# A change to a kernel

A Trainium2 kernel in raw Bass. Each change is traced through the code before it is run; then its result is given, and at the end why.

## The inputs

From the reference program:

~~~python
D_MODEL = 1024
BATCH = 1
SEQ = 512
DEPTH = 1
HEAD_DIM = 64
N_HEADS_SB = 8
N_HEADS_DIL = 8
D_SB = N_HEADS_SB * HEAD_DIM
D_DIL = N_HEADS_DIL * HEAD_DIM
D_MIX = D_SB + D_DIL
D_FF = 2816
DIL_CONFIGS = ((128, 1), (512, 4), (2048, 16))
BLOCK = 128
N_BUCKETS = 32
MAX_DISTANCE = 2048
N_MOD = 9
EPS = 1e-6
NEG_INF = -1e30
kernel_name = 'hybrid_stickbreak_dilated_macaron_adaln'
_drawn_inputs = setup_inputs
def setup_inputs(seed: int = 0) -> dict:
    key = jax.random.key(seed)
    ks = jax.random.split(key, 20)
    f32 = jnp.float32
    def nrm(k, shape, scale):
        return jax.random.normal(k, shape, f32) * scale
    def gain(k, shape):
        return 1.0 + 0.05 * jax.random.normal(k, shape, f32)
    L, D = DEPTH, D_MODEL
    return {
        'x': nrm(ks[0], (BATCH, SEQ, D), 1.0),
        'c': nrm(ks[1], (BATCH, D), 1.0),
        'w_ada': nrm(ks[2], (L, D, N_MOD * D), 0.5 * D ** -0.5),
        'b_ada': nrm(ks[3], (L, N_MOD * D), 0.02),
        'g_ffn1': gain(ks[4], (L, D)),
        'w1_gate': nrm(ks[5], (L, D, D_FF), D ** -0.5),
        'w1_up': nrm(ks[6], (L, D, D_FF), D ** -0.5),
        'w1_down': nrm(ks[7], (L, D_FF, D), D_FF ** -0.5),
        'g_mix': gain(ks[8], (L, D)),
        'w_in': nrm(ks[9], (L, D, 3 * D_MIX), D ** -0.5),
        'g_sb_out': gain(ks[10], (L, N_HEADS_SB, HEAD_DIM)),
        'g_dil_out': gain(ks[11], (L, N_HEADS_DIL, HEAD_DIM)),
        'w_out': nrm(ks[12], (L, D_MIX, D), D_MIX ** -0.5),
        'rel_bias': nrm(ks[13], (N_BUCKETS, N_HEADS_DIL), 0.5),
        'g_ffn2': gain(ks[14], (L, D)),
        'w2_gate': nrm(ks[15], (L, D, D_FF), D ** -0.5),
        'w2_up': nrm(ks[16], (L, D, D_FF), D ** -0.5),
        'w2_down': nrm(ks[17], (L, D_FF, D), D_FF ** -0.5),
        'g_final': gain(ks[18], (D,)),
    }
def setup_inputs(seed=0):
    import zlib
    import numpy as np
    out = dict(_drawn_inputs(seed))
    spreads = {}
    factors = {'g_ffn1': 7.683, 'g_mix': 3.881, 'g_sb_out': 26.643, 'g_dil_out': 26.973, 'g_ffn2': 7.951}
    for name, (base, spread) in spreads.items():
        noise = np.random.default_rng([zlib.crc32(name.encode()), seed]).standard_normal(out[name].shape)
        drawn = base * np.exp(spread * noise) if base else spread * noise
        out[name] = jnp.asarray(drawn.astype(out[name].dtype))
    for name, factor in factors.items():
        out[name] = (out[name] * factor).astype(out[name].dtype)
    return out
~~~

## The kernel

This version passes the check below. Parts that the changes do not touch are left out, as marked.

~~~python
import numpy as np
import concourse.bass as bass
from concourse import mybir
from contextlib import ExitStack
SEQ, D, D_FF, DH = 512, 1024, 2816, 64
P = 128
KC = D // P
FC = D_FF // P
NB = SEQ // P
PAIRS = 8
N_SB = 4
D_GRP = 512
# ... lines 13 to 16 left out
ADA_FIRST, ADA_COLS = 8, 256
ADA_BLOCKS = 9 * D // ADA_COLS
ARENA = 2 * FC * SEQ
SLOT = 2048
def build(nc, x, c, w_ada, b_ada, g_ffn1, w1_gate, w1_up, w1_down, g_mix, w_in, g_sb_out, g_dil_out, w_out,
# ... lines 22 to 25 left out
    ds = bass.ds
    ctx = ExitStack()
    with ctx:
        def sb(name, shape, dt=f32):
            return ctx.enter_context(nc.sbuf_tensor(name, shape, dt))
        def sem(name):
            return ctx.enter_context(nc.semaphore(name))
        xT = sb("xT", [P, KC * SEQ])
        hh = sb("hh", [P, KC, SEQ], f32r)
        hl = sb("hl", [P, KC, SEQ], f32r)
        w_raw = sb("w_raw", [P, 2 * SLOT])
# ... lines 37 to 47 stand in the diff
        hgate = sb("hgate", [P, 3 * KC])
        csil = sb("csil", [P, KC])
        eps = sb("eps", [P, 2])
# ... lines 51 to 56 left out
        def place(name, shape, dt=f32):
            size = 4 * int(np.prod(shape[1:]))
            assert at[0] + size <= 4 * ARENA
# ... lines 60 to 68 stand in the diff
        guh = place("guh", [P, FC * SEQ], f32r)
        gul = place("gul", [P, FC * SEQ], f32r)
# ... lines 71 to 74 left out
        kh, kl = place("kh", [P, SEQ], f32r), place("kl", [P, SEQ], f32r)
        vsb = place("vsb", [P, SEQ])
        vph = place("vph", [P, NB, 3, DH], f32r)
        vpl = place("vpl", [P, NB, 3, DH], f32r)
# ... lines 79 to 84 stand in the diff
        gut = [tmp[:, 2, :], tmp[:, 3, :]]
        ssum = tmp[:, 4, :]
        adaf = ada[:, :, :].rearrange("p t n -> p (t n)")
        tbl = [adaf[:, SEQ * n:SEQ * n + SEQ] for n in range(2)]
        ident_r, ntri, nones, negm = (maskr[:, n, :] for n in range(4))
        ps = ctx.enter_context(nc.psum_tensor("ps", [P, 8, SEQ], f32))
# ... lines 91 to 96 stand in the diff
                    (ap[:, 512:1280].rearrange("p (b n) -> p b n", b=2), ps[:, b0 + 1:b0 + 3, 0:384])]
        OFF = [0, 512, 896, 1152]
        PB = [(0, 0), (1, 0), (2, 0), (2, 256)]
        WID = [SEQ - P * j for j in range(NB)]
        by_token = bank(B_P).rearrange("p (b e n) -> p b e n", b=NB, e=2)
        s_vec, s_masks, s_x, s_oneh, s_rel1, s_ones = (sem(n) for n in ("s_vec", "s_masks", "s_x", "s_oneh", "s_rel1", "s_ones"))
        s_maskr, s_vect, s_vecs, s_csil, s_eps = (sem(n) for n in ("s_maskr", "s_vect", "s_vecs", "s_csil", "s_eps"))
# ... lines 104 to 111 stand in the diff
                               loaded=sem(f"s_loaded_{name}"), his=sem(f"s_hi_{name}"),
                               split=sem(f"s_split_{name}"))
        s_sq, s_ssum, s_stat, s_ln, s_rstd = (sem(n) for n in ("s_sq", "s_ssum", "s_stat", "s_ln", "s_rstd"))
        s_t, s_h, s_hh, s_hl = (sem(n) for n in ("s_t", "s_h", "s_hh", "s_hl"))
        s_gate, s_sil, s_up, s_gu, s_guh, s_gul = (sem(n) for n in ("s_gate", "s_sil", "s_up", "s_gu", "s_guh", "s_gul"))
        s_half, s_y, s_xn = sem("s_half"), sem("s_y"), sem("s_xn")
        s_pq, s_qh, s_qr, s_pk, s_kh, s_kr = (sem(n) for n in ("s_pq", "s_qh", "s_qr", "s_pk", "s_kh", "s_kr"))
        s_pv, s_vsb, s_vt, s_vh, s_vr, s_vz = (sem(n) for n in ("s_pv", "s_vsb", "s_vt", "s_vh", "s_vr", "s_vz"))
        s_s, s_abs, s_e, s_l, s_sp, s_sph, s_spl = (sem(n) for n in ("s_s", "s_abs", "s_e", "s_l", "s_sp", "s_sph", "s_spl"))
        s_tr, s_w, s_wh, s_wlo = (sem(n) for n in ("s_tr", "s_w", "s_wh", "s_wlo"))
        s_avh = sem("s_avh")
        s_tbl = [sem("s_tbl0"), sem("s_tbl1")]
# ... lines 124 to 135 stand in the diff
            return xT[:, SEQ * ch:SEQ * ch + SEQ]
        def part(t, n):
            return t[:, OFF[n]:OFF[n] + WID[n]]
        block = ctx.enter_context(nc.Block())
# ... lines 140 to 164 stand in the diff
            sp.wait_ge(slots["A"]["split"], N_OUT + 1)
            sp.wait_ge(slots["B"]["split"], N_OUT + 1)
            with sp.Fori(0, N_SB) as p:
                for j, name in enumerate("qkv"):
                    load(name, p, wi[:, :, ds(p * P + j * D_GRP, P)])
            def load_table(h):
# ... lines 171 to 177 stand in the diff
                for j, name in enumerate("qkv"):
                    lo_col = (p - N_SB) * P + (j + 3) * D_GRP
                    load(name, p, wi[:, :, lo_col:lo_col + P])
                if p > N_SB:
                    for h in (2 * p, 2 * p + 1):
                        sp.wait_ge(s_nm, h - H0 - 1)
                        load_table(h)
            for name in "qkv":
                sp.wait_ge(slots[name]["split"], PAIRS + 1)
            wo = w_out[0].rearrange("(t p) n -> p t n", p=P)
# ... lines 188 to 227 stand in the diff
            with pool.Fori(0, N_SB) as p:
                for r in range(2):
                    h = 2 * p + r
                    pool.wait_ge(s_sp, h + 1)
                    pool.wait_ge(s_tr, h + 1)
# ... lines 233 to 241 stand in the diff
            def hi(name, n):
                s = slots[name]
                act.wait_ge(s["loaded"], 16 * n + 16)
                fn(s["hi"], s["raw"], ACT.Copy).then_inc(s["his"], 1)
            parts = [(b_ada[0].rearrange("(r n) -> r n", n=P), 0, 72), (c[0].rearrange("(r n) -> r n", n=P), 72, 8),
                     (g_ffn1[0].rearrange("(r n) -> r n", n=P), 80, 8), (g_mix[0].rearrange("(r n) -> r n", n=P), 88, 8),
                     (g_ffn2[0].rearrange("(r n) -> r n", n=P), 96, 8), (g_final.rearrange("(r n) -> r n", n=P), 104, 8),
                     (g_sb_out[0].rearrange("(a b) n -> a (b n)", b=2), 112, 4),
# ... lines 250 to 269 stand in the diff
            act.wait_ge(s_brow, 1)
            fn(brow[0:8, 0:512], ps[0:8, 2, :], ACT.Copy).then_inc(s_browc, 1)
# ... lines 272 to 303 stand in the diff
                        fn(sil[r], bank(r), ACT.Silu).then_inc(s_sil, 1)
                    hi("A", n0 + i + 1)
# ... lines 306 to 317 stand in the diff
                down(6, 0, False)
                down(7, 1, True)
            hi("A", N_FFN1)
            ffn(0, N_FFN1, N_DOWN1)
# ... lines 322 to 333 stand in the diff
                act.wait_ge(s_abs, h + 1)
                fn(E[r][:], E[r][:], ACT.Exp, scale=-1.0).then_inc(s_e, 1)
                act.wait_ge(s_e, h + 1)
                fn(E[r][:], E[r][:], ACT.Ln, bias=eps[:, 1:2]).then_inc(s_l, 1)
# ... lines 338 to 345 left out
            def dil_exp(h, r):
                act.wait_ge(s_nm, h - H0 + 1)
                for n in range(NB):
                    last = fn(part(E[r], n), part(E[r], n), ACT.Exp, bias=stats[:, r, 1, n:n + 1],
                              accum_out=stats[:, r, 2, n:n + 1])
# ... lines 351 to 366 left out
            def mix_pair(p, dil, proj):
# ... lines 368 to 382 left out
                if proj:
                    evac_v(p + 1)
                head_out(p)
            nc.scalar.preload_act_table_set("natural_log_exp_and_others")
# ... lines 387 to 409 stand in the diff
                act.wait_ge(s_ft, ch + 1)
                fn(o_nat[:, :, P * ch:P * ch + P], bank(ch % 2).rearrange("p (b n) -> p b n", b=NB),
                   ACT.Copy).then_inc(s_fo, 1)
        @block.vector
        def _(dve):
            tt, stt = nc.vector.tensor_tensor, nc.vector.scalar_tensor_tensor
            def lo(name, n):
                s = slots[name]
                dve.wait_ge(s["his"], n + 1)
                tt(s["lo"], s["raw"], s["hi"].bitcast(f32), ALU.subtract).then_inc(s["split"], 1)
            for s in slots.values():
                dve.sem_inc(s["split"], 1)
            dve.sem_inc(s_xn, 2)
            dve.sem_inc(s_gu, 2)
# ... lines 424 to 447 stand in the diff
                tt(mod[:, ds(o, 2)], ps[:, B_MOD, col:col + 2], vecs[:, ds(o, 2)], ALU.add).then_inc(s_modv, 1)
            def amplitude(k, count):
                stt(amp[:, KC * k:KC * k + KC], mod[:, 24 * k + 8:24 * k + 16], 1.0, vecs[:, 80 + 8 * k:88 + 8 * k],
                    ALU.add, ALU.mult).then_inc(s_amp, 1)
                dve.wait_ge(s_amp, count)
            def gate_of(k, factor, count):
                nc.vector.tensor_scalar(hgate[:, KC * k:KC * k + KC], mod[:, 24 * k + 16:24 * k + 24], factor, None,
                                        ALU.mult).then_inc(s_amp, 1)
                dve.wait_ge(s_amp, count)
            def modulated(k):
                dve.wait_ge(s_rstd, k + 1)
                def h_lo(ch):
# ... lines 460 to 465 stand in the diff
                                            mod[:, 24 * k + ch:24 * k + ch + 1], ALU.mult, ALU.add).then_inc(s_h, 1)
# ... lines 467 to 469 left out
                nc.vector.memset(ssum, 0.0).then_inc(s_ssum, 1)
            def residual(y, ch, b, k, g):
                dve.wait_ge(s_y, y + 1)
                xs = xT[:, ds(ch * SEQ, SEQ)]
# ... lines 474 to 487 stand in the diff
                        tt(gut[r], sil[r], bank(2 + r), ALU.mult).then_inc(s_gu, 1)
# ... lines 489 to 517 stand in the diff
            def stick_abs(h, r):
# ... lines 519 to 530 left out
            def dil_scores(h, r):
# ... lines 532 to 534 left out
                for n in range(NB):
                    b, o = PB[n]
                    last = nc.vector.tensor_tensor_reduce(
                        out=part(E[r], n), in0=ps[:, B_Z[r] + b, o:o + WID[n]], in1=tbl[r][:, P * n:SEQ],
                        scale=1.0, scalar=-3.0e38, op0=ALU.add, op1=ALU.max, accum_out=stats[:, r, 0, n:n + 1])
# ... lines 540 to 560 left out
            def mix_pair(p, dil, proj):
# ... lines 562 to 583 left out
                    v_lo(p + 1)
# ... lines 585 to 595 stand in the diff
            with dve.Fori(N_SB, PAIRS - 1) as p:
# ... lines 597 to 613 stand in the diff
                if ch >= 2:
                    dve.wait_ge(s_ft, ch - 1)
                stt(sil[ch % 2], X(ch), vecs[:, 104 + ch:105 + ch], ssum, ALU.mult, ALU.mult).then_inc(s_fy, 1)
        @block.tensor
        def _(pe):
            mm = nc.tensor.matmul
            def product(dst, w_h, w_l, a_h, a_l, start, stop):
                mm(dst, w_h, a_h, start=start, stop=False, skip_group_check=True)
                mm(dst, w_h, a_l, start=False, stop=False, skip_group_check=True)
                return mm(dst, w_l, a_h, start=False, stop=stop, skip_group_check=True)
            def tile(name, t, cols, col):
                s = slots[name]
                o = t * cols + col
# ... lines 627 to 636 stand in the diff
                    pe.wait_ge(s_xev, ch - 1)
                for b in range(NB):
                    last = nc.tensor.transpose(ps[:, ch % 2, P * b:P * b + P], x_nat[:, b, P * ch:P * ch + P], ident[:])
                last.then_inc(s_xt, 1)
# ... lines 641 to 706 stand in the diff
            def values_by_token(p):
                pe.wait_ge(s_vsb, p + 1)
# ... lines 709 to 755 left out
            def mix_pair(p, dil, proj):
# ... lines 757 to 774 left out
                if proj:
# ... lines 776 to 785 stand in the diff
            with pe.Fori(N_SB, PAIRS - 1) as p:
                mix_pair(p, True, True)
            mix_pair(PAIRS - 1, True, False)
            pe.wait_ge(s_ol, PAIRS)
            with pe.Fori(0, 2) as i:
                for r in range(4):
                    name = "AABB"[r]
                    pe.wait_ge(slots[name]["split"], N_OUT + i + 2)
                    pe.wait_ge(s_xn, 4 * i + r + Y_OUT + 1)
                    for k in range(KC):
                        w_h, w_l = tile(name, k, 256, P * (r % 2))
                        o = SEQ * k
# ... lines 798 to 805 stand in the diff
                pe.wait_ge(s_fy, ch + 1)
# ... lines 807 to 813 left out
def _shape_constants():
    import math
    k, q = np.arange(P)[:, None], np.arange(P)[None, :]
    masks = np.stack([
# ... lines 818 to 850 left out
~~~

## The check

Each version is built for the chip and then run in the instruction-level simulator with its race detector on. The run must end, and the outputs must be finite and agree with the reference within bounds. A version can fail by a data race, a semaphore race, a deadlock, NaN or inf, wrong values, a read of memory that it has not written, or a refusal by the build. The simulator fills memory that was never written with NaN and refuses most reads of bytes that still belong to an earlier tile.

## Change 1, to the kernel above

~~~diff
--- before.py
+++ after.py
@@ -37,11 +37,11 @@
         w_hi = sb("w_hi", [P, 2 * SLOT], f32r)
         w_lo = sb("w_lo", [P, 2 * SLOT], f32r)
         ada = sb("ada", [P, 8, ADA_COLS])
+        ada_acc = sb("ada_acc", [P, 2, ADA_COLS])
+        sumsq = sb("sumsq", [P, NB])
         tmp = sb("tmp", [P, 5, SEQ])
         ident = sb("ident", [P, P])
-        halves = sb("halves", [P, P])
         ones = sb("ones", [P, P])
-        maskr = sb("maskr", [P, 4, P], f32r)
         vecs = sb("vecs", [P, 120])
         mod = sb("mod", [P, 72])
         amp = sb("amp", [P, 3 * KC])
@@ -60,9 +60,10 @@
             at[0] += size
             return nc.alloc_sbuf_tensor_at(name, shape, dt, offset=arena_at + at[0] - size)
         x_nat = place("x_nat", [P, NB, D])
-        ada0 = [place(f"ada0_{b}", [P, 8, ADA_COLS]) for b in range(ADA_FIRST)]
+        ada0 = [place(f"ada0_{b}", [P, 8, 2, P]) for b in range(ADA_FIRST)]
         rows = place("rows", [P, P])
-        maskf = place("maskf", [P, 5, P])
+        maskf = place("maskf", [P, P])
+        diag = place("diag", [P, 2, P])
         oneh = place("oneh", [P, ROW])
         brow = place("brow", [P, ROW])
         at[0] = 0
@@ -79,6 +80,9 @@
         E = [place("E0", [P, PACK]), place("E1", [P, PACK])]
         sph, spl = place("sph", [P, PACK], f32r), place("spl", [P, PACK], f32r)
         wth, wtl = place("wth", [P, PACK], f32r), place("wtl", [P, PACK], f32r)
+        maskm = place("maskm", [P, 5, P])
+        maskr = place("maskr", [P, 4, P], f32r)
+        halves = maskm[:, 4, :]
         at[0] = 0
         o_nat = place("o_nat", [P, NB, D])
         sil = [tmp[:, 0, :], tmp[:, 1, :]]
@@ -91,6 +95,7 @@
         def bank(n):
             return ps[:, n, :]
         B_Y, B_MOD, B_ST = (4, 5), 6, 7
+        B_MOD0 = (4, 5, 6)
         B_Z, B_O, B_P = (0, 3), 6, 7
         def two(ap, b0):
             return [(ap[:, 0:512], bank(b0)),
@@ -104,8 +109,10 @@
         s_xt, s_xev, s_brow, s_browc, s_browd = (sem(n) for n in ("s_xt", "s_xev", "s_brow", "s_browc", "s_browd"))
         s_ada0 = [sem(f"s_ada0_{n}") for n in range(ADA_FIRST)]
         s_sump, s_sumv, s_mod0, s_modv0, s_amp = (sem(n) for n in ("s_sump", "s_sumv", "s_mod0", "s_modv0", "s_amp"))
-        s_adal, s_adac, s_adap, s_adam, s_modv = (sem(n) for n in ("s_adal", "s_adac", "s_adap", "s_adam", "s_modv"))
-        s_adav = sem("s_adav")
+        s_adal = [sem("s_adal0"), sem("s_adal1")]
+        s_adah, s_adac, s_adap, s_adam, s_modv = (sem(n) for n in ("s_adah", "s_adac", "s_adap", "s_adam", "s_modv"))
+        s_adax, s_adav, s_amp0 = sem("s_adax"), sem("s_adav"), sem("s_amp0")
+        s_sumsq, s_diag, s_bcast = sem("s_sumsq"), sem("s_diag"), sem("s_bcast")
         slots = {}
         for name, o, n in (("A", 0, SLOT), ("B", SLOT, SLOT), ("q", 0, 1024), ("k", 1024, 1024), ("v", 2048, 1024)):
             slots[name] = dict(raw=w_raw[:, o:o + n], hi=w_hi[:, o:o + n], lo=w_lo[:, o:o + n],
@@ -124,12 +131,12 @@
         s_zt, s_nm, s_ex, s_rd, s_pn = (sem(n) for n in ("s_zt", "s_nm", "s_ex", "s_rd", "s_pn"))
         s_osq, s_ost, s_oln, s_ors, s_ot, s_oh, s_ol = (
             sem(n) for n in ("s_osq", "s_ost", "s_oln", "s_ors", "s_ot", "s_oh", "s_ol"))
-        s_copies = sem("s_copies")
+        s_copies, s_ident = sem("s_copies"), sem("s_ident")
         s_fy, s_ft, s_fo, s_out = sem("s_fy"), sem("s_ft"), sem("s_fo"), sem("s_out")
         N_FFN1, N_DOWN1, N_OUT, N_FFN2, N_DOWN2 = 0, 11, 19, 21, 32
         GB, DB = FC // 2, KC
-        ADA_LOOP = 2 * GB
-        ADA_OUT = ADA_BLOCKS - ADA_FIRST - ADA_LOOP
+        ADA_LOOP = ADA_BLOCKS - ADA_FIRST
+        ADA_DOWN = ADA_LOOP - 2 * GB
         H0 = 2 * N_SB
         Y_OUT, Y_FFN2 = KC, 2 * KC
         def X(ch):
@@ -140,25 +147,51 @@
         @block.sync
         def _(sp):
             wv = w_ada[0].rearrange("(t p) n -> p t n", p=P)
-            for b in range(ADA_FIRST):
-                sp.dma_start(ada0[b][:], wv[:, :, b * ADA_COLS:(b + 1) * ADA_COLS]).then_inc(s_ada0[b], 16)
+            def load_first(b):
+                for m in range(2):
+                    sp.dma_start(ada0[b][:, :, m, :], wv[:, :, m * D + P * b:m * D + P * b + P]).then_inc(s_ada0[b], 16)
+            def load_ada(n):
+                for e, free in enumerate((s_adah, s_adap)):
+                    sp.wait_ge(free, n + 1)
+                    sp.dma_start(ada[:, 4 * e:4 * e + 4, :], wv[:, 4 * e:4 * e + 4, ds((n + ADA_FIRST) * ADA_COLS, ADA_COLS)]
+                                 ).then_inc(s_adal[e], 16)
             def load(name, n, src):
                 s = slots[name]
                 sp.wait_ge(s["split"], n + 1)
                 t, cols = src.shape[1], src.shape[2]
                 dst = s["raw"][:, 0:t * cols].rearrange("p (t n) -> p t n", t=t)
                 sp.dma_start(dst, src).then_inc(s["loaded"], 16)
-            def load_ffn(wg, wu, wd, n0, n1):
+            def load_ffn(f, wg, wu, wd, n0, n1):
                 g = wg[0].rearrange("(t p) n -> p t n", p=P)
                 u = wu[0].rearrange("(t p) n -> p t n", p=P)
                 d = wd[0].rearrange("(t p) n -> p t n", p=P)
-                with sp.Fori(0, GB) as i:
+                if f == 0:
+                    sp.wait_ge(s_masks, 16)
+                    sp.dma_start(x_nat[:], x[0].rearrange("(b p) d -> p b d", p=P)).then_inc(s_x, 16)
+                    load_first(0)
+                    load("A", n0, g[:, :, 0:256])
+                    load_first(1)
+                    load("B", n0, u[:, :, 0:256])
+                    for b in range(2, ADA_FIRST):
+                        load_first(b)
+                    load_ada(0)
+                    load_ada(1)
+                with sp.Fori(1 - f, GB) as i:
                     load("A", n0 + i, g[:, :, ds(i * 256, 256)])
+                    if f == 0:
+                        load_ada(2 * i)
                     load("B", n0 + i, u[:, :, ds(i * 256, 256)])
-                with sp.Fori(0, DB) as m:
+                    if f == 0:
+                        load_ada(2 * i + 1)
+                with sp.Fori(0, ADA_DOWN) as m:
                     load("A", n1 + m, d[:, 0:11, ds(m * P, P)])
                     load("B", n1 + m, d[:, 11:22, ds(m * P, P)])
-            load_ffn(w1_gate, w1_up, w1_down, N_FFN1, N_DOWN1)
+                    if f == 0:
+                        load_ada(m + 2 * GB)
+                for m in range(ADA_DOWN, DB):
+                    load("A", n1 + m, d[:, 0:11, m * P:m * P + P])
+                    load("B", n1 + m, d[:, 11:22, m * P:m * P + P])
+            load_ffn(0, w1_gate, w1_up, w1_down, N_FFN1, N_DOWN1)
             sp.wait_ge(s_browd, 16)
             sp.dma_start(bias_copies, bias_rows.unsqueeze(1).broadcast_to([8, P, ROW])).then_inc(s_copies, 16)
             wi = w_in[0].rearrange("(t p) n -> p t n", p=P)
@@ -171,7 +204,7 @@
                 src = bass.AP(tensor=bias_copies.tensor, offset=(h - H0) * P * ROW + P - 1, ap=[[ROW - 1, P], [1, SEQ]])
                 sp.dma_start(tbl[h % 2], src).then_inc(s_tbl[h % 2], 16)
             sp.wait_ge(s_copies, 16)
-            sp.wait_ge(s_adam, ADA_LOOP + 1)
+            sp.wait_ge(s_adap, ADA_LOOP + 1)
             load_table(H0)
             load_table(H0 + 1)
             for p in range(N_SB, PAIRS):
@@ -188,40 +221,46 @@
             with sp.Fori(0, 2) as i:
                 load("A", N_OUT + i, wo[:, :, ds(i * 512, 256)])
                 load("B", N_OUT + i, wo[:, :, ds(i * 512 + 256, 256)])
-            load_ffn(w2_gate, w2_up, w2_down, N_FFN2, N_DOWN2)
+            load_ffn(1, w2_gate, w2_up, w2_down, N_FFN2, N_DOWN2)
             ov = out[0].rearrange("(b p) d -> p b d", p=P)
             for n in range(4):
                 sp.wait_ge(s_fo, 2 * n + 2)
                 sp.dma_start(ov[:, :, 256 * n:256 * n + 256], o_nat[:, :, 256 * n:256 * n + 256]).then_inc(s_out, 16)
             sp.wait_ge(s_out, 64)
-        def ada_sums(tt, wait_ge, a, chain, base, done):
-            cs = csil[:, :].unsqueeze(2).broadcast_to([P, KC, ADA_COLS])
-            tt(a[:, :, :], a[:, :, :], cs, ALU.mult).then_inc(chain, 1)
-            wait_ge(chain, base + 1)
-            tt(a[:, 0:4, :], a[:, 0:4, :], a[:, 4:8, :], ALU.add).then_inc(chain, 1)
-            wait_ge(chain, base + 2)
-            tt(a[:, 0:2, :], a[:, 0:2, :], a[:, 2:4, :], ALU.add).then_inc(chain, 1)
-            wait_ge(chain, base + 3)
-            tt(a[:, 0, :], a[:, 0, :], a[:, 1, :], ALU.add).then_inc(done, 1)
-        ADA_POOL, ADA_DVE = (1, 4, 6), (0, 2, 3, 5, 7)
+        ADA_POOL, ADA_DVE = (0, 2, 4, 6), (1, 3, 5, 7)
         @block.gpsimd
         def _(pool):
+            pool.sem_inc(s_adah, 1)
+            pool.sem_inc(s_adap, 1)
             nc.gpsimd.memset(rel[:], 1.0).then_inc(s_rel1, 1)
             nc.gpsimd.memset(ones[:], 1.0).then_inc(s_ones, 1)
             nc.gpsimd.memset(eps[:, 0:1], EPS).then_inc(s_eps, 1)
             nc.gpsimd.memset(eps[:, 1:2], 1.0).then_inc(s_eps, 1)
+            def add_chunk(a, t, acc):
+                if t == 0:
+                    return nc.gpsimd.tensor_scalar(acc, a, csil[:, 0:1], None, ALU.mult)
+                return nc.gpsimd.scalar_tensor_tensor(acc, a, csil[:, t:t + 1], acc, ALU.mult, ALU.add)
             pool.wait_ge(s_csil, 1)
             for n, b in enumerate(ADA_POOL):
-                pool.wait_ge(s_ada0[b], 16)
-                ada_sums(nc.gpsimd.tensor_tensor, pool.wait_ge, ada0[b], s_adac, 3 * n, s_sump)
-            wv = w_ada[0].rearrange("(t p) n -> p t n", p=P)
-            def ada_block(n):
-                pool.wait_ge(s_adam, n + 1)
-                pool.dma_start(ada[:], wv[:, :, ds((n + ADA_FIRST) * ADA_COLS, ADA_COLS)]).then_inc(s_adal, 16)
-                pool.wait_ge(s_adal, 16 * n + 16)
-                ada_sums(nc.gpsimd.tensor_tensor, pool.wait_ge, ada, s_adac, 3 * len(ADA_POOL) + 3 * n, s_adap)
-            with pool.Fori(0, ADA_LOOP) as n:
-                ada_block(n)
+                pool.wait_ge(s_ada0[b], 32)
+                a = ada0[b][:, :, :, :].rearrange("p t m n -> p t (m n)")
+                for t in range(KC):
+                    if t > 0:
+                        pool.wait_ge(s_adax, 7 * n + t)
+                    add_chunk(a[:, t, :], t, a[:, 0, :]).then_inc(s_adax if t < 7 else s_sump, 1)
+            with pool.Fori(0, ADA_LOOP // 2) as i:
+                for r in range(2):
+                    n = 2 * i + r
+                    pool.wait_ge(s_adam, n + 1)
+                    for t in range(KC):
+                        if t % 4 == 0:
+                            pool.wait_ge(s_adal[t // 4], 16 * n + 16)
+                        if t == 4:
+                            pool.wait_ge(s_adah, n + 2)
+                        elif t > 0:
+                            pool.wait_ge(s_adac, 6 * n + t - t // 4)
+                        done = s_adah if t == 3 else s_adap if t == 7 else s_adac
+                        add_chunk(ada[:, t, :], t, ada_acc[:, r, :]).then_inc(done, 1)
             pool.wait_ge(s_hl, 2 * KC)
             nc.gpsimd.memset(vph[:].bitcast(f32), 0.0).then_inc(s_vz, 1)
             nc.gpsimd.memset(vpl[:].bitcast(f32), 0.0).then_inc(s_vz, 1)
@@ -233,9 +272,6 @@
                     nc.gpsimd.tensor_tensor(sph[:], E[r][:], ones[:, 0:1].broadcast_to([P, PACK]), ALU.mult).then_inc(s_sph, 1)
                     pool.wait_ge(s_sph, h + 1)
                     nc.gpsimd.tensor_tensor(spl[:], E[r][:], sph[:].bitcast(f32), ALU.subtract).then_inc(s_spl, 1)
-            pool.wait_ge(s_nm, 2 * PAIRS - H0)
-            with pool.Fori(ADA_LOOP, ADA_LOOP + ADA_OUT) as n:
-                ada_block(n)
         @block.scalar
         def _(act):
             fn = nc.scalar.activation
@@ -250,20 +286,21 @@
                      (g_dil_out[0].rearrange("(a b) n -> a (b n)", b=2), 116, 4)]
             for src, o, n in parts:
                 act.dma_start(rows[o:o + n, :], src).then_inc(s_vec, 16)
-            act.dma_start(maskf[:], masks.rearrange("m p n -> p m n")).then_inc(s_masks, 16)
-            act.dma_start(x_nat[:], x[0].rearrange("(b p) d -> p b d", p=P)).then_inc(s_x, 16)
+            act.dma_start(maskf[:], masks[0]).then_inc(s_masks, 16)
             act.dma_start(oneh[0:33, :], onehot).then_inc(s_oneh, 16)
             act.wait_ge(s_rel1, 1)
             act.dma_start(rel[0:32, :], rel_bias).then_inc(s_oneh, 16)
             act.sem_inc(s_sil, 2)
             act.sem_inc(s_oln, 1)
             act.wait_ge(s_masks, 16)
-            fn(ident[:], maskf[:, 0, :], ACT.Copy).then_inc(s_maskr, 1)
-            fn(halves[:], maskf[:, 4, :], ACT.Copy).then_inc(s_maskr, 1)
-            fn(maskr[:], maskf[:, 0:4, :], ACT.Copy).then_inc(s_maskr, 1)
+            fn(ident[:], maskf[:], ACT.Copy).then_inc(s_ident, 1)
             act.wait_ge(s_eps, 2)
             act.wait_ge(s_vecs, 1)
             fn(csil[:], vecs[:, 72:80], ACT.Silu).then_inc(s_csil, 1)
+            act.wait_ge(s_x, 16)
+            for b in range(NB):
+                fn(tmp[:, 0:2, :].rearrange("p a n -> p (a n)"), x_nat[:, b, :], ACT.Square,
+                   accum_out=sumsq[:, b:b + 1]).then_inc(s_sumsq, 1)
             for ch in range(KC):
                 act.wait_ge(s_xt, ch + 1)
                 fn(X(ch), bank(ch % 2), ACT.Copy).then_inc(s_xev, 1)
@@ -272,32 +309,38 @@
             fn(brow[0:8, 512:640], ps[0:8, 3, 0:128], ACT.Copy).then_inc(s_browc, 1)
             act.wait_ge(s_browc, 2)
             act.dma_start(bias_rows, brow[0:8, :]).then_inc(s_browd, 16)
-            for ch in range(KC):
-                act.wait_ge(s_xev, ch + 1)
-                if ch >= 2:
-                    act.wait_ge(s_ssum, ch)
-                fn(gut[ch % 2], X(ch), ACT.Square).then_inc(s_sq, 1)
             def rstd(k):
                 nc.scalar.preload_act_table_set("natural_log_exp_and_others")
-                act.wait_ge(s_stat, k + 1)
+                if k == 0:
+                    act.wait_ge(s_bcast, NB)
+                else:
+                    act.wait_ge(s_stat, k)
                 fn(ssum, bank(B_ST), ACT.Ln, bias=eps[:, 0:1], scale=1.0 / D).then_inc(s_ln, 1)
                 act.wait_ge(s_ln, k + 1)
                 fn(ssum, ssum, ACT.Exp, scale=-0.5).then_inc(s_rstd, 1)
+            def ada_product(n):
+                b = ADA_DVE[n]
+                act.wait_ge(s_ada0[b], 32)
+                for t in range(KC):
+                    last = fn(ada0[b][:, t, :, :], ada0[b][:, t, :, :], ACT.Copy, scale=csil[:, t:t + 1])
+                last.then_inc(s_adav, 1)
             def modulated(k):
                 rstd(k)
                 for ch in range(KC):
+                    if k == 0 and ch % 2 == 0:
+                        ada_product(ch // 2)
                     act.wait_ge(s_h, KC * k + ch + 1)
                     fn(hh[:, ch, :], sil[ch % 2], ACT.Copy).then_inc(s_hh, 1)
             def square(k, ch, buf):
                 act.wait_ge(s_xn, KC * (k - 1) + ch + 3)
-                act.wait_ge(s_ssum, 9 * k + ch)
+                act.wait_ge(s_ssum, 9 * (k - 1) + ch)
                 fn(gut[buf], xT[:, ds(ch * SEQ, SEQ)], ACT.Square).then_inc(s_sq, 1)
             def ffn(f, n0, n1):
+                hi("B", n0)
                 modulated(2 * f)
                 nc.scalar.preload_act_table_set("silu_and_others")
                 with act.Fori(0, GB) as i:
                     j0 = 2 * i + FC * f
-                    hi("B", n0 + i)
                     for r in range(2):
                         act.wait_ge(s_gate, j0 + r + 1)
                         act.wait_ge(s_gu, j0 + r + 1)
@@ -306,12 +349,14 @@
                     for r in range(2):
                         act.wait_ge(s_gu, j0 + r + 3)
                         fn(guh[:, ds(i * 1024 + SEQ * r, SEQ)], gut[r], ACT.Copy).then_inc(s_guh, 1)
+                    hi("B", n0 + i + 1)
                 def down(m, r, last):
-                    hi("B", n1 + m)
                     if not last:
                         act.wait_ge(s_half, KC * f + m + 1)
                         hi("A", n1 + m + 1)
                     square(2 * f + 1, m, r)
+                    if not last:
+                        hi("B", n1 + m + 1)
                 with act.Fori(0, 3) as i:
                     for r in range(2):
                         down(2 * i + r, r, False)
@@ -322,12 +367,12 @@
             def evac_q(p):
                 act.wait_ge(s_pq, p + 1)
                 fn(qh[:], bank(B_P), ACT.Copy, scale=DH ** -0.5).then_inc(s_qh, 1)
-            def evac_k(p):
+            def evac_k(p, b=B_P):
                 act.wait_ge(s_pk, p + 1)
-                fn(kh[:], bank(B_P), ACT.Copy).then_inc(s_kh, 1)
-            def evac_v(p):
+                fn(kh[:], bank(b), ACT.Copy).then_inc(s_kh, 1)
+            def evac_v(p, b=B_P):
                 act.wait_ge(s_pv, p + 1)
-                fn(vsb[:], bank(B_P), ACT.Copy).then_inc(s_vsb, 1)
+                fn(vsb[:], bank(b), ACT.Copy).then_inc(s_vsb, 1)
                 act.wait_ge(s_vt, p + 1)
                 fn(vph[:, :, 0:3:2, :], by_token, ACT.Copy).then_inc(s_vh, 1)
             def stick_softplus(h, r):
@@ -387,23 +432,32 @@
             for name in "qkv":
                 act.wait_ge(s_half, KC)
                 hi(name, 0)
+            act.wait_ge(s_stat, 1)
+            act.dma_start(maskm[:], masks.rearrange("m p n -> p m n")).then_inc(s_masks, 16)
             modulated(1)
+            act.wait_ge(s_masks, 32)
+            fn(maskr[:], maskm[:, 0:4, :], ACT.Copy).then_inc(s_maskr, 1)
             evac_q(0)
-            evac_k(0)
+            evac_k(0, B_O)
             act.wait_ge(s_vz, 2)
-            evac_v(0)
+            evac_v(0, B_Z[0])
             with act.Fori(0, N_SB) as p:
                 mix_pair(p, False, True)
             with act.Fori(N_SB, PAIRS - 1) as p:
                 mix_pair(p, True, True)
             mix_pair(PAIRS - 1, True, False)
             hi("A", N_OUT)
-            with act.Fori(0, 2) as i:
-                hi("B", N_OUT + i)
+            hi("B", N_OUT)
+            with act.Fori(0, 1) as i:
                 for r in range(4):
                     square(2, 4 * i + r, r % 2)
                     if r == 1:
                         hi("A", N_OUT + i + 1)
+                hi("B", N_OUT + i + 1)
+            for r in range(4):
+                square(2, 4 + r, r % 2)
+                if r == 1:
+                    hi("A", N_OUT + 2)
             ffn(1, N_FFN2, N_DOWN2)
             rstd(3)
             for ch in range(KC):
@@ -424,24 +478,29 @@
             dve.sem_inc(s_wlo, 2)
             dve.sem_inc(s_ot, 1)
             dve.sem_inc(s_modv, 1)
-            nc.vector.memset(ssum, 0.0).then_inc(s_ssum, 1)
             dve.wait_ge(s_vect, 1)
             nc.vector.tensor_copy(vecs[:], ps[:, 4, 0:120]).then_inc(s_vecs, 1)
-            dve.wait_ge(s_csil, 1)
+            for b in range(NB):
+                dve.wait_ge(s_sumsq, b + 1)
+                if b >= 2:
+                    dve.wait_ge(s_bcast, b - 1)
+                nc.vector.tensor_scalar(diag[:, b % 2, :], ident[:], sumsq[:, b:b + 1], None, ALU.mult).then_inc(s_diag, 1)
             def add_squares(k, ch, buf):
-                dve.wait_ge(s_sq, KC * k + ch + 1)
-                dve.wait_ge(s_ssum, 9 * k + ch + 1)
+                dve.wait_ge(s_sq, KC * (k - 1) + ch + 1)
+                dve.wait_ge(s_ssum, 9 * (k - 1) + ch + 1)
                 tt(ssum, ssum, gut[buf], ALU.add).then_inc(s_ssum, 1)
-            for n, b in enumerate(ADA_DVE):
-                dve.wait_ge(s_ada0[b], 16)
-                ada_sums(tt, dve.wait_ge, ada0[b], s_adav, 3 * n, s_sumv)
-                if n == 3:
-                    for ch in range(KC):
-                        add_squares(0, ch, ch % 2)
-            lo("A", N_FFN1)
-            dve.wait_ge(s_mod0, 1)
-            tt(mod[:, 0:2 * ADA_FIRST], ps[:, B_MOD, 0:2 * ADA_FIRST], vecs[:, 0:2 * ADA_FIRST], ALU.add).then_inc(s_modv0, 1)
-            dve.wait_ge(s_modv0, 1)
+            def ada_first(n):
+                dve.wait_ge(s_adav, n + 1)
+                a = ada0[ADA_DVE[n]][:, :, :, :].rearrange("p t m n -> p t (m n)")
+                tt(a[:, 0:4, :], a[:, 0:4, :], a[:, 4:8, :], ALU.add).then_inc(s_sumv, 1)
+                dve.wait_ge(s_sumv, 2 * n + 1)
+                tt(a[:, 0:2, :], a[:, 0:2, :], a[:, 2:4, :], ALU.add).then_inc(s_sumv, 1)
+            def mod_first(ch):
+                dve.wait_ge(s_mod0, ch + 1)
+                tt(mod[:, ch:ch + KC + 1:KC], ps[:, B_MOD0[ch % 3], 0:2], vecs[:, ch:ch + KC + 1:KC], ALU.add).then_inc(s_modv0, 1)
+                dve.wait_ge(s_modv0, ch + 1)
+                stt(amp[:, ch:ch + 1], mod[:, KC + ch:KC + ch + 1], 1.0, vecs[:, 80 + ch:81 + ch], ALU.add, ALU.mult).then_inc(s_amp0, 1)
+                dve.wait_ge(s_amp0, ch + 1)
             def ada_vec(n, col):
                 dve.wait_ge(s_adam, n + 2)
                 o = 2 * ADA_FIRST + 2 * n
@@ -460,6 +519,11 @@
                     dve.wait_ge(s_hh, KC * k + ch + 1)
                     tt(hl[:, ch, :], sil[ch % 2], hh[:, ch, :].bitcast(f32), ALU.subtract).then_inc(s_hl, 1)
                 for ch in range(KC):
+                    if k == 0:
+                        if ch % 2 == 1:
+                            ada_first(ch // 2)
+                        mod_first(ch)
+                        dve.wait_ge(s_xev, ch + 1)
                     tt(gut[ch % 2], X(ch), ssum, ALU.mult).then_inc(s_t, 1)
                     dve.wait_ge(s_t, KC * k + ch + 1)
                     nc.vector.tensor_scalar(sil[ch % 2], gut[ch % 2], amp[:, KC * k + ch:KC * k + ch + 1],
@@ -474,14 +538,14 @@
                 stt(xs, bank(b), hgate[:, ds(ch + KC * g, 1)], xs, ALU.mult, ALU.add).then_inc(s_xn, 1)
                 add_squares(k, ch, b % 2)
             def ffn(f, n0, n1):
+                lo("B", n0)
                 modulated(2 * f)
                 dve.wait_ge(s_browd, 16)
                 with dve.Fori(0, GB) as i:
                     j0 = 2 * i + FC * f
-                    lo("B", n0 + i)
+                    lo("A", n0 + i + 1)
                     if f == 0:
                         ada_vec(2 * i, 0)
-                    lo("A", n0 + i + 1)
                     for r in range(2):
                         dve.wait_ge(s_sil, j0 + r + 3)
                         dve.wait_ge(s_up, j0 + r + 1)
@@ -489,29 +553,33 @@
                         dve.wait_ge(s_guh, j0 + r + 1)
                         o = i * 1024 + SEQ * r
                         tt(gul[:, ds(o, SEQ)], gut[r], guh[:, ds(o, SEQ)].bitcast(f32), ALU.subtract).then_inc(s_gul, 1)
+                    lo("B", n0 + i + 1)
                     if f == 0:
                         ada_vec(2 * i + 1, 2)
                 if f == 0:
-                    dve.wait_ge(s_modv, ADA_LOOP + 1)
-                    gate_of(0, 0.5, 2)
+                    dve.wait_ge(s_modv, 2 * GB + 1)
+                    gate_of(0, 0.5, 1)
                 def down(m, r, last):
-                    lo("B", n1 + m)
                     if not last:
                         lo("A", n1 + m + 1)
                     residual(Y_FFN2 * f + m, m, B_Y[r], 2 * f + 1, 2 * f)
+                    if not last:
+                        lo("B", n1 + m + 1)
                 with dve.Fori(0, 3) as i:
                     for r in range(2):
                         down(2 * i + r, r, False)
+                        if f == 0:
+                            ada_vec(2 * i + r + 2 * GB, 4 * r)
                 down(6, 0, False)
                 down(7, 1, True)
-            amplitude(0, 1)
+            lo("A", N_FFN1)
             ffn(0, N_FFN1, N_DOWN1)
             def q_lo(p):
                 dve.wait_ge(s_qh, p + 1)
                 stt(ql[:], bank(B_P), DH ** -0.5, qh[:].bitcast(f32), ALU.mult, ALU.subtract).then_inc(s_qr, 1)
-            def k_lo(p):
+            def k_lo(p, b=B_P):
                 dve.wait_ge(s_kh, p + 1)
-                tt(kl[:], bank(B_P), kh[:].bitcast(f32), ALU.subtract).then_inc(s_kr, 1)
+                tt(kl[:], bank(b), kh[:].bitcast(f32), ALU.subtract).then_inc(s_kr, 1)
             def v_lo(p):
                 dve.wait_ge(s_vh, p + 1)
                 tt(vpl[:, :, 0:3:2, :], by_token, vph[:, :, 0:3:2, :].bitcast(f32), ALU.subtract).then_inc(s_vr, 1)
@@ -585,11 +653,14 @@
                 head_out(p)
             for name in "qkv":
                 lo(name, 0)
-            amplitude(1, 3)
-            gate_of(1, 1.0, 4)
+            dve.wait_ge(s_modv, ADA_LOOP + 1)
+            amplitude(1, 2)
+            gate_of(1, 1.0, 3)
+            amplitude(2, 4)
+            gate_of(2, 0.5, 5)
             modulated(1)
             q_lo(0)
-            k_lo(0)
+            k_lo(0, B_O)
             v_lo(0)
             with dve.Fori(0, N_SB) as p:
                 mix_pair(p, False, True)
@@ -597,17 +668,17 @@
                 mix_pair(p, True, True)
             mix_pair(PAIRS - 1, True, False)
             lo("A", N_OUT)
-            with dve.Fori(0, 2) as i:
-                lo("B", N_OUT + i)
+            lo("B", N_OUT)
+            with dve.Fori(0, 1) as i:
                 for r in range(4):
                     residual(4 * i + r + Y_OUT, 4 * i + r, B_Y[r % 2], 2, 1)
-                    if r < 3:
-                        ada_vec(3 * i + r + ADA_LOOP, 2 * r)
                     if r == 1:
                         lo("A", N_OUT + i + 1)
-            dve.wait_ge(s_modv, ADA_LOOP + ADA_OUT + 1)
-            amplitude(2, 5)
-            gate_of(2, 0.5, 6)
+                lo("B", N_OUT + i + 1)
+            for r in range(4):
+                residual(Y_OUT + 4 + r, 4 + r, B_Y[r % 2], 2, 1)
+                if r == 1:
+                    lo("A", N_OUT + 2)
             ffn(1, N_FFN2, N_DOWN2)
             dve.wait_ge(s_rstd, 4)
             for ch in range(KC):
@@ -627,10 +698,14 @@
                 return s["hi"][:, o:o + P], s["lo"][:, o:o + P]
             pe.sem_inc(s_avh, 1)
             pe.sem_inc(s_tr, 1)
-            pe.sem_inc(s_adam, 1)
+            pe.sem_inc(s_adam, 2)
             pe.wait_ge(s_vec, 128)
-            pe.wait_ge(s_maskr, 1)
+            pe.wait_ge(s_ident, 1)
             nc.tensor.transpose(ps[:, 4, 0:120], rows[0:120, :], ident[0:120, 0:120]).then_inc(s_vect, 1)
+            pe.wait_ge(s_ones, 1)
+            for b in range(NB):
+                pe.wait_ge(s_diag, b + 1)
+                mm(ps[:, B_ST, P * b:P * b + P], ones[:], diag[:, b % 2, :], start=True, stop=True).then_inc(s_bcast, 1)
             pe.wait_ge(s_x, 16)
             for ch in range(KC):
                 if ch >= 2:
@@ -641,66 +716,90 @@
             pe.wait_ge(s_oneh, 32)
             mm(ps[0:8, 2, :], rel[0:33, 0:8], oneh[0:33, 0:512], start=True, stop=True)
             mm(ps[0:8, 3, 0:128], rel[0:33, 0:8], oneh[0:33, 512:640], start=True, stop=True).then_inc(s_brow, 1)
-            pe.wait_ge(s_ones, 1)
             def stat(k):
-                pe.wait_ge(s_ssum, 9 * k + 9)
+                pe.wait_ge(s_ssum, 9 * k)
                 mm(bank(B_ST), ones[:], ssum, start=True, stop=True).then_inc(s_stat, 1)
-            def ada_columns(a, col):
+            def modulation_first(ch):
+                own = ch in ADA_POOL
+                if own:
+                    pe.wait_ge(s_sump, ADA_POOL.index(ch) + 1)
+                else:
+                    pe.wait_ge(s_sumv, 2 * ADA_DVE.index(ch) + 2)
+                if ch >= 3:
+                    pe.wait_ge(s_modv0, ch - 2)
+                for m in range(2):
+                    for t in range(1 if own else 2):
+                        last = mm(ps[:, B_MOD0[ch % 3], m:m + 1], ada0[ch][:, t, m, :], ones[:, 0:1], start=t == 0,
+                                  stop=own or t == 1)
+                last.then_inc(s_mod0, 1)
+            def ada_block(n, r, col):
+                pe.wait_ge(s_adap, n + 2)
+                pe.wait_ge(s_modv, n + 1)
                 for e in range(2):
-                    last = mm(ps[:, B_MOD, col + e:col + e + 1], a[:, 0, P * e:P * e + P], ones[:, 0:1],
+                    last = mm(ps[:, B_MOD, col + e:col + e + 1], ada_acc[:, r, P * e:P * e + P], ones[:, 0:1],
                               start=True, stop=True)
-                return last
-            stat(0)
-            for b in range(ADA_FIRST):
-                if b in ADA_POOL:
-                    pe.wait_ge(s_sump, ADA_POOL.index(b) + 1)
-                else:
-                    pe.wait_ge(s_sumv, ADA_DVE.index(b) + 1)
-                last = ada_columns(ada0[b], 2 * b)
-            last.then_inc(s_mod0, 1)
-            def ada_block(n, col):
-                pe.wait_ge(s_adap, n + 1)
-                pe.wait_ge(s_modv, n + 1)
-                ada_columns(ada, col).then_inc(s_adam, 1)
+                last.then_inc(s_adam, 1)
             def ffn(f, n0, n1):
-                with pe.Fori(0, GB) as i:
+                for name, free in (("A", s_sil), ("B", s_gu)):
+                    pe.wait_ge(slots[name]["split"], n0 + 2)
+                    pe.wait_ge(free, FC * f + 2)
+                for k in range(KC):
+                    if f == 0 and k == 0:
+                        pe.wait_ge(s_browc, 2)
+                        modulation_first(0)
+                        modulation_first(1)
+                    if f == 0 and 1 <= k < KC - 1:
+                        modulation_first(k + 1)
+                    pe.wait_ge(s_hl, 16 * f + k + 1)
+                    for n, name in enumerate("AB"):
+                        for r in range(2):
+                            w_h, w_l = tile(name, k, 256, P * r)
+                            last = product(bank(2 * n + r), w_h, w_l, hh[:, k, :], hl[:, k, :], k == 0, k == KC - 1)
+                            if k == KC - 1:
+                                last.then_inc(s_gate if n == 0 else s_up, 1)
+                if f == 0:
+                    pe.wait_ge(s_modv0, KC)
+                    ada_block(0, 0, 0)
+                    ada_block(1, 1, 2)
+                with pe.Fori(1, GB) as i:
                     j0 = 2 * i + FC * f
                     for name, free, done, b0 in (("A", s_sil, s_gate, 0), ("B", s_gu, s_up, 2)):
                         pe.wait_ge(slots[name]["split"], n0 + i + 2)
                         for r in range(2):
                             pe.wait_ge(free, j0 + r + 1)
                             for k in range(KC):
-                                if name == "A" and r == 0:
-                                    pe.wait_ge(s_hl, 16 * f + k + 1)
                                 w_h, w_l = tile(name, k, 256, P * r)
                                 last = product(bank(b0 + r), w_h, w_l, hh[:, k, :], hl[:, k, :], k == 0, k == KC - 1)
                             last.then_inc(done, 1)
                         if f == 0:
-                            ada_block(2 * i + (name == "B"), 2 * (name == "B"))
-                with pe.Fori(0, 4) as i:
+                            e = int(name == "B")
+                            ada_block(2 * i + e, e, 2 * e)
+                def down(m, r):
+                    pe.wait_ge(s_xn, m + Y_FFN2 * f + 1)
+                    for n, name in enumerate("AB"):
+                        pe.wait_ge(slots[name]["split"], n1 + m + 2)
+                        pe.wait_ge(s_gul, FC * f + 11 * n + 11)
+                        for k in range(11):
+                            w_h, w_l = tile(name, k, P, 0)
+                            o = SEQ * (11 * n + k)
+                            last = product(bank(B_Y[r]), w_h, w_l, guh[:, o:o + SEQ], gul[:, o:o + SEQ],
+                                           n == 0 and k == 0, n == 1 and k == 10)
+                        if n == 0:
+                            last.then_inc(s_half, 1)
+                    last.then_inc(s_y, 1)
+                with pe.Fori(0, ADA_DOWN // 2) as i:
                     for r in range(2):
-                        m = 2 * i + r
-                        pe.wait_ge(s_xn, m + Y_FFN2 * f + 1)
-                        for n, name in enumerate("AB"):
-                            pe.wait_ge(slots[name]["split"], n1 + m + 2)
-                            pe.wait_ge(s_gul, FC * f + 11 * n + 11)
-                            for k in range(11):
-                                w_h, w_l = tile(name, k, P, 0)
-                                o = SEQ * (11 * n + k)
-                                last = product(bank(B_Y[r]), w_h, w_l, guh[:, o:o + SEQ], gul[:, o:o + SEQ],
-                                               n == 0 and k == 0, n == 1 and k == 10)
-                            if n == 0:
-                                last.then_inc(s_half, 1)
-                        last.then_inc(s_y, 1)
+                        down(2 * i + r, r)
+                        if f == 0:
+                            ada_block(2 * i + r + 2 * GB, r, 4 * r)
+                down(6, 0)
+                down(7, 1)
                 stat(2 * f + 1)
             ffn(0, N_FFN1, N_DOWN1)
             def project(name, p, free, count, done):
                 pe.wait_ge(slots[name]["split"], p + 2)
-                if free is not None:
-                    pe.wait_ge(free, count)
+                pe.wait_ge(free, count)
                 for k in range(KC):
-                    if name == "q" and free is None:
-                        pe.wait_ge(s_hl, KC + k + 1)
                     w_h, w_l = tile(name, k, P, 0)
                     last = product(bank(B_P), w_h, w_l, hh[:, k, :], hl[:, k, :], k == 0, k == KC - 1)
                 last.then_inc(done, 1)
@@ -776,10 +875,18 @@
                     values_by_token(p + 1)
                     pe.wait_ge(s_vr, p + 2)
                 pe.wait_ge(s_osq, p + 1)
-                mm(bank(B_P), halves[:], gut[0], start=True, stop=True).then_inc(s_ost, 1)
-            project("q", 0, None, 0, s_pq)
-            project("k", 0, s_qr, 1, s_pk)
-            project("v", 0, s_kr, 1, s_pv)
+                mm(bank(B_P), halves, gut[0], start=True, stop=True).then_inc(s_ost, 1)
+            for name in "qkv":
+                pe.wait_ge(slots[name]["split"], 2)
+            for k in range(KC):
+                pe.wait_ge(s_hl, KC + k + 1)
+                for name, b, done in (("q", B_P, s_pq), ("k", B_O, s_pk), ("v", B_Z[0], s_pv)):
+                    w_h, w_l = tile(name, k, P, 0)
+                    last = product(bank(b), w_h, w_l, hh[:, k, :], hl[:, k, :], k == 0, k == KC - 1)
+                    if k == KC - 1:
+                        last.then_inc(done, 1)
+            pe.wait_ge(s_kr, 1)
+            pe.wait_ge(s_maskr, 1)
             values_by_token(0)
             with pe.Fori(0, N_SB) as p:
                 mix_pair(p, False, True)
@@ -798,8 +905,6 @@
                         last = product(bank(B_Y[r % 2]), w_h, w_l, oTh[:, o:o + SEQ], oTl[:, o:o + SEQ], k == 0,
                                        k == KC - 1)
                     last.then_inc(s_y, 1)
-                    if r < 3:
-                        ada_block(3 * i + r + ADA_LOOP, 2 * r)
             stat(2)
             ffn(1, N_FFN2, N_DOWN2)
             for ch in range(KC):
~~~

### Trace

1. Hunks, in diff order.
- SBUF: adds `ada_acc` and `sumsq`, drops the resident `halves` and `maskr`.
- Arena, first layout: `ada0` becomes `[P, 8, 2, P]`, `maskf` shrinks, `diag` is new. Third layout gains `maskm`, `maskr` and the view `halves`.
- `B_MOD0 = (4, 5, 6)`; semaphores `s_adah`, `s_adal[2]`, `s_adax`, `s_amp0`, `s_sumsq`, `s_diag`, `s_bcast`, `s_ident`. `ADA_LOOP` = 28, `ADA_DOWN` = 6.
- Sync queue: takes over x and the ada loads. Pool: chunked accumulation into `ada_acc`. Scalar: Square with accumulator, `ada_product`, hi("B") moved earlier, masks reloaded.
- Vector: `diag`, `ada_first`, `mod_first`, `add_squares` counts shifted, `ada_vec` calls moved, amplitudes moved.
- Tensor: `pe.sem_inc(s_adam, 2)`, broadcast matmuls, `modulation_first`, a peeled FFN iteration, new `ada_block`, k-outer q/k/v projection.

2. Arena space. The first layout is 16384 (x_nat) + 65536 (ada0) + 512 + 512 + 1024 + two rows of ROW. The brow copies fill columns 0:640, so taking ROW = 640 gives 5120 and a total of 89088 bytes. The limit is 4·22528 = 90112, so it fits. The third layout's start is left out in part; the visible additions are 2560 + 2048 bytes.

3. Statistics. `accum_out=sumsq[:, b:b+1]` gives the sum for token 128b+p. `diag` is ident times it, and ones.T @ diag broadcasts it into bank 7, columns 128b on. Does `diag` get overwritten early? At b=2 the vector queue waits `s_bcast` >= 1, the matmul that read buffer 0. Closed. `s_ssum`: the memset in modulated(0) gives 1, eight adds give 9, and `stat(1)` waits 9. For k=2, memset gives 10 and adds give 18, matching 9k. `s_stat` reaches 3 for rstd(3), which waits 3. Closed.

4. First modulation blocks. ada0[b] holds columns 128b and D+128b, and `mod[:, ch:ch+9:8]` receives columns ch and ch+8. Own blocks 0, 2, 4, 6 on Pool: t=1 waits `s_adax` >= 7n+1, and t=0..6 give seven increments. The even and odd sets match. Odd ch: `ada_product(0)` at ACT ch=0, `ada_first(0)` at DVE ch=1, `s_sumv` = 2, and the PE waits 2. Can this cycle? PE sits in `modulation_first(1)` while DVE finishes ch=0, which needs `s_mod0` >= 1, already given. At k=2 PE runs `modulation_first(3)`, which needs `s_sumv` >= 4 from DVE ch=3; DVE gets there with `s_mod0` = 3. The loop has no cycle in the printed lines.

5. Banks 4, 5, 6 in that phase. Bank 4 held `ps[:, 4, 0:120]`, read by the vecs copy. `modulation_first(0)` waits `s_sump`, which follows `s_csil`, which follows `s_vecs`. Bank reuse at ch=3 waits `s_modv0` >= 1. Banks 2 and 3 are guarded by `pe.wait_ge(s_browc, 2)`. Closed.

6. Loads of `ada`. `s_adah` and `s_adap` start at 1. load_ada(0) passes both. Pool block 0: t=0,1,2 give `s_adac` 1..3, t=3 gives `s_adah` = 2, t=4,5,6 give `s_adac` 4..6, t=7 gives `s_adap` = 2. The wait 6n+t−t//4 is 1, 2, 3 for t=1..3 and 4, 5, 6 for t=5..7, each the previous chunk's increment. load_ada(1) waits 2 on each. Last, n=27: `s_adap` = 29 = ADA_LOOP+1, the table loads' wait. Closed.

7. The accumulator's two halves. `pe.sem_inc(s_adam, 2)` replaces the 1. Pool waits `s_adam` >= n+1 before block n: blocks 0 and 1 pass at 2, and block 2 needs 3, the increment of PE block 0. That is right for two halves. After PE block n finishes, `s_adam` is n+3.

8. Who else waits on `s_adam`? `ada_vec(n, col)` is unchanged: `dve.wait_ge(s_adam, n + 2)`. With a start of 1 that meant PE block n was done. With a start of 2, n+2 means only block n−1 is done. For n=0 the wait is for 2, which the initial increment alone meets. Is the read ordered by some other line?

9. Trace of n=0. DVE in FFN1, i=0: `lo("A", n0 + i + 1)` waits the high part of A(1). ACT makes it after `fn(sil[r], ...)`, which waits `s_gate` >= 2, raised by the last PE products of k=7. DVE then runs `tt(mod[:, ds(16, 2)], ps[:, B_MOD, 0:2], ...)`. PE, after those products, waits `s_modv0` >= 8 and runs `ada_block(0, 0, 0)`: it waits `s_adap` >= 2 and `s_modv` >= 1, and writes bank 6 columns 0 and 1. `s_modv` starts at 1, so PE does not wait for the vector read. The vector engine's last dependency on PE is the gate product, which stands before the matmul. Nothing orders the write of bank 6 columns 0:2 and its read in either direction.

10. n=1: `ada_vec(1, 2)` waits `s_adam` >= 3, which is block 0. PE block 1 needs only `s_adap` >= 3 and `s_modv` >= 2, given by ada_vec(0). Its write of columns 2:4 is also unordered with the read. In a middle trip, n=10, the wait is 12 while block 10 finishes at 13. Last, n=27 in the down loop: the wait is 29 while the finish is 30. Every block has the fault. The PSUM page of the Trainium skill also says that a TensorE write and a VectorE read in one bank and quadrant at the same time is a collision error, and that a semaphore must guard it by bank.

11. Could a hang or a NaN come before? The waits became weaker, so the fault itself blocks nothing. A stale read of bank 6 columns 0:2 would return chunk 5's modulation sums, finite but wrong. Columns 2:4 may be unwritten, so a read of memory not written could follow, but only after the unordered pair of n=0.

12. Remaining places. Slot B: hi/lo of B run n0..n0+11 in the FFN, then to n1+7. The output stage makes 19 and 20, and ffn(1) makes 21. Slot A likewise reaches 21. `maskm` is loaded after `s_stat` >= 1, which follows all reads of `gul`. `halves` and `maskr` are read after `s_maskr` >= 1, behind `s_masks` >= 32. The projections use banks 7, 6 and 0, and evac_k, k_lo and evac_v name the same ones. Chunk operations on Pool touch SBUF only. Whether the builder accepts `scalar_tensor_tensor` there, or an AP scale with Copy, the Trainium skill does not say.

13. Weighing. The certain fault is the off-by-one between `pe.sem_inc(s_adam, 2)` and `dve.wait_ge(s_adam, n + 2)`. It leaves PE's write and the vector engine's read of bank 6 unordered from the first loop block. Wrong values or NaN rank behind it, and a build refusal is only a residual possibility. The forecast is a data race on PSUM in FFN1, at `ada_vec(0, 0)` against `ada_block(0, 0, 0)`.

Verdict before the run: it fails with a data race (chance of passing: 4 in 100).

### Result

The version was refused by the build.

~~~text
ValueError: I-374: Engine Pool is invalid for TensorScalarPtr instruction. Must be DVE. A scalar_tensor_tensor runs only on the Vector engine (DVE), and the compiler refuses the program. Use nc.vector.scalar_tensor_tensor
  line 953, in kernel: build(nc, *args)
  line 231, in build: @block.gpsimd
  line 250, in _: add_chunk(a[:, t, :], t, a[:, 0, :]).then_inc(s_adax if t < 7 else s_sump, 1)
  line 242, in add_chunk: return nc.gpsimd.scalar_tensor_tensor(acc, a, csil[:, t:t + 1], acc, ALU.mult, ALU.add)
~~~

## Trying a fix

The build refuses `scalar_tensor_tensor` on Pool: line 242, in `add_chunk`, reached from the first chunk loop at line 250. The `t == 0` call had already returned, so the first refused call is t = 1. Change 1 brought this in by replacing `ada_sums`; the `ada` loop shares the helper. Pool needs a broadcast multiply and an add, both `tensor_tensor`, with a completion wait between them. A block makes seven products, so their running count is 7n + t, then 28 + 7n + t in the loop. Mending `add_chunk` covers both callers and keeps the chunk scheme. Separately, steps 8 to 10 hold: `pe.sem_inc(s_adam, 2)` makes block n finish at n + 3, while `ada_vec` waits for n + 2. That wait is raised too.

~~~diff
--- before.py
+++ after.py
@@ -113,4 +113,5 @@
         s_adah, s_adac, s_adap, s_adam, s_modv = (sem(n) for n in ("s_adah", "s_adac", "s_adap", "s_adam", "s_modv"))
         s_adax, s_adav, s_amp0 = sem("s_adax"), sem("s_adav"), sem("s_amp0")
+        s_adaw = sem("s_adaw")
         s_sumsq, s_diag, s_bcast = sem("s_sumsq"), sem("s_diag"), sem("s_bcast")
         slots = {}
@@ -237,8 +238,11 @@
             nc.gpsimd.memset(eps[:, 0:1], EPS).then_inc(s_eps, 1)
             nc.gpsimd.memset(eps[:, 1:2], 1.0).then_inc(s_eps, 1)
-            def add_chunk(a, t, acc):
+            def add_chunk(a, t, acc, count):
+                cs = csil[:, t:t + 1].broadcast_to([P, ADA_COLS])
                 if t == 0:
-                    return nc.gpsimd.tensor_scalar(acc, a, csil[:, 0:1], None, ALU.mult)
-                return nc.gpsimd.scalar_tensor_tensor(acc, a, csil[:, t:t + 1], acc, ALU.mult, ALU.add)
+                    return nc.gpsimd.tensor_tensor(acc, a, cs, ALU.mult)
+                nc.gpsimd.tensor_tensor(a, a, cs, ALU.mult).then_inc(s_adaw, 1)
+                pool.wait_ge(s_adaw, count)
+                return nc.gpsimd.tensor_tensor(acc, acc, a, ALU.add)
             pool.wait_ge(s_csil, 1)
             for n, b in enumerate(ADA_POOL):
@@ -248,5 +252,5 @@
                     if t > 0:
                         pool.wait_ge(s_adax, 7 * n + t)
-                    add_chunk(a[:, t, :], t, a[:, 0, :]).then_inc(s_adax if t < 7 else s_sump, 1)
+                    add_chunk(a[:, t, :], t, a[:, 0, :], 7 * n + t).then_inc(s_adax if t < 7 else s_sump, 1)
             with pool.Fori(0, ADA_LOOP // 2) as i:
                 for r in range(2):
@@ -261,5 +265,5 @@
                             pool.wait_ge(s_adac, 6 * n + t - t // 4)
                         done = s_adah if t == 3 else s_adap if t == 7 else s_adac
-                        add_chunk(ada[:, t, :], t, ada_acc[:, r, :]).then_inc(done, 1)
+                        add_chunk(ada[:, t, :], t, ada_acc[:, r, :], 7 * len(ADA_POOL) + 7 * n + t).then_inc(done, 1)
             pool.wait_ge(s_hl, 2 * KC)
             nc.gpsimd.memset(vph[:].bitcast(f32), 0.0).then_inc(s_vz, 1)
@@ -503,5 +507,5 @@
                 dve.wait_ge(s_amp0, ch + 1)
             def ada_vec(n, col):
-                dve.wait_ge(s_adam, n + 2)
+                dve.wait_ge(s_adam, n + 3)
                 o = 2 * ADA_FIRST + 2 * n
                 tt(mod[:, ds(o, 2)], ps[:, B_MOD, col:col + 2], vecs[:, ds(o, 2)], ALU.add).then_inc(s_modv, 1)
~~~

The passing version already ran `tensor_tensor` with a broadcast operand on Pool. Each in-place product is waited for before its add, and `s_adah` and `s_adap` still free `ada` only after those adds. The product count ends at 28 + 196 = 224. Waiting for n + 3 closes no cycle, because block n needs only the previous `ada_vec`. What remains is what the early refusal hid: the pointer scale on Copy, and the left-out lines. Chance of passing: 70 in 100.

The patched version failed with a data race.

~~~text
RaceCondition: Single-core race (core 0)
WRITE(tmp) without proper synchronization with prior op WRITE(tmp) which is Activation instruction #14, but this WRITE is only synchronized with Activation instructions through #12.
Prior Instruction I-686 : ACT Activation wait:S[s_x]>=16 out=[dt.float32@tmp_set:[[2560, 128], [1, 1024]], dt.float32@sumsq_set:[[4, 128], [1, 1]]] in=[dt.float32@x_nat_49_set:[[4096, 128], [1, 1024]], 0, 1, 0] func=ActivationFunctionType.Square  update:S[s_sumsq]++1
Current Instruction I-687 : ACT Activation out=[dt.float32@tmp_set:[[2560, 128], [1, 1024]], dt.float32@sumsq_set+1:[[4, 128], [1, 1]]] in=[dt.float32@x_nat_49_set+1024:[[4096, 128], [1, 1024]], 0, 1, 0] func=ActivationFunctionType.Square  update:S[s_sumsq]++1
~~~

### A second try, on top of the first

The first refusal is gone: the build completes, and the run stops at a race that it hid. Both instructions are scalar-engine Squares from change 1's `for b in range(NB)` loop. I-686 reads `x_nat` from its start and I-687 reads from +1024, so they are b = 0 and b = 1. Both write the same 1024 scratch columns, `tmp[:, 0:2, :]`, while `sumsq` has its own column for each b. The prior write is Activation #14; the current one is synchronized only through #12, since nothing in the loop waits for `s_sumsq`. Square b needs the b increments of its predecessors before it writes, so the wait is `s_sumsq` >= b. Four separate scratch areas would also do, but need space. The pairs b = 1, 2 and b = 2, 3 have the same slip, and the one line covers them.

~~~diff
--- before.py
+++ after.py
@@ -304,4 +304,5 @@
             act.wait_ge(s_x, 16)
             for b in range(NB):
+                act.wait_ge(s_sumsq, b)
                 fn(tmp[:, 0:2, :].rearrange("p a n -> p (a n)"), x_nat[:, b, :], ACT.Square,
                    accum_out=sumsq[:, b:b + 1]).then_inc(s_sumsq, 1)
~~~

Each Square raises `s_sumsq` by one, so the waits for 0, 1, 2 and 3 are met by earlier trips alone and cannot deadlock. The vector engine waits for 4 before it reuses the scratch columns as `sil`, and `csil` is complete once the first Square is. No space or semaphore is added. The build now accepts everything; the risk left is another unordered pair later in the run, likely in or beside left-out lines. Chance of passing: 77 in 100.

The patched version passed the check.

The runs confirm both cures for the check: Pool now multiplies and adds with `tensor_tensor`, and each Square waits for the one before. The patched version was not run on a chip. The `n + 3` wait was not tested alone. The first patch also replaced the `tensor_scalar` of `t == 0`, which no message had refused. The fused multiply-add is given up, as is any overlap between Squares. The first forecast's "block n needs only the previous `ada_vec`" is false: `ada_block` also waits for `s_adap`.

## Why change 1 failed

An operation has to be one that its engine may execute, and the builder decides this whatever the semaphores say; the rule comes from the message. Before the change `ada_sums` kept Pool to `tensor_tensor`, and `stt` was bound to the Vector engine.

The runs showed a second rule: two scalar-engine activations that write the same bytes must be ordered through a wait or an explicit drain for the check, even where nothing reads those bytes. It does not reach every engine: the matmuls of `product` write one bank three times with no wait between them. Nothing in the printed code reads what the Squares leave in `tmp`, and each has its own column of `sumsq`, so the added wait answers the check and orders bytes on which no output depends. Before the change the squares alternated `gut[ch % 2]` and waited for `s_ssum` from `ch >= 2`.

On a chip. The build refuses this version, so no program exists and nothing reaches a chip.

The trace in hindsight. Step 12 reached the place and left open whether the builder accepts `scalar_tensor_tensor` on Pool. Step 13 then ranked a refusal as "only a residual possibility". That weight was not earned: in the printed code before the change, Pool arithmetic used only `tensor_tensor` and `memset`, so a new instruction on that engine was a risk to settle early. A refusal also comes before any race can be seen. Step 4 counted the `s_adax` increments of an instruction whose legality was still open.

The fault of steps 8 to 10 is sound by the counts: after `pe.sem_inc(s_adam, 2)` the wait `n + 2` covers only block n−1. The patched version waits for `n + 3`, so it is gone there. As a race it never showed in a run, because the first patch mended it together with the refusal.

Step 3 passed over the four Squares that all write `tmp[:, 0:2, :]` with no wait between them. The check objected to exactly this once the build went through. Step 13's forecast of a race in FFN1 missed this earlier one.

To carry over. When a change gives an engine an instruction that the engine did not run before, settle first whether the build allows it there, because a refusal comes before any race found by counting semaphores.
